# A change to a kernel

A Trainium2 kernel in raw Bass. Each change is traced through the code before it is run; then its result is given, and at the end why.

## The inputs

From the reference program:

~~~python
D_MODEL = 2048
BATCH = 1
SEQ = 256
DEPTH = 1
D_RNN = 2048
N_RNN_BLOCKS = 8
RNN_BLOCK = D_RNN // N_RNN_BLOCKS
CONV_WIDTH = 4
LRU_C = 8.0
N_Q_HEADS = 32
N_KV_HEADS = 4
HEAD_DIM = 64
Q_GROUP = N_Q_HEADS // N_KV_HEADS
WINDOW = 128
ATTN_BLOCK = 128
ROPE_THETA = 10000.0
D_FF = 4 * D_MODEL
RMS_EPS = 1e-6
NEG_INF = -1e30
IN_SPLITS = (D_RNN, D_RNN, N_Q_HEADS * HEAD_DIM, N_KV_HEADS * HEAD_DIM, N_KV_HEADS * HEAD_DIM, D_MODEL, D_MODEL)
IN_OFFSETS = tuple(int(o) for o in np.cumsum(IN_SPLITS)[:-1])
D_IN = int(sum(IN_SPLITS))
Q_CHUNK = 128
A_CONFIGS = ((128, 1), (512, 4), (2048, 16))
N_A_GROUPS = len(A_CONFIGS)
A_HEADS_PER_GROUP = 4
A_HEADS = N_A_GROUPS * A_HEADS_PER_GROUP
A_BLOCK = 128
B_HEADS = 8
MOBA_BLOCK = 256
MOBA_TOPK = 3
C_KV_HEADS = 3
C_GROUP = 4
C_HEADS = C_KV_HEADS * C_GROUP
CMP_STRIDE = 16
CMP_LEN = 2 * CMP_STRIDE
CMP_HIDDEN = 128
SLC_BLOCK = 64
SLC_TOPN = 16
WIN = 512
FORCE_SCORE = 1e9
N_HEADS = A_HEADS + B_HEADS + C_HEADS
def setup_inputs(seed=0):
    out = dict(first_inputs(seed))
    for name, value in second_inputs(seed + 1).items():
        if name != "x":
            out[name + "_2"] = value
    return out
def setup_inputs(seed=0):
    import zlib
    import numpy as np
    out = dict(_drawn_inputs(seed))
    spreads = {}
    factors = {'b_rg_a': 8.0,
     'b_rg_x': 8.0,
     'attn_sinks': 3.353,
     'norm_attn_2': 4.933,
     'conv_b_2': 6.184,
     'norm_mlp_2': 5.65}
    for name, (base, spread) in spreads.items():
        noise = np.random.default_rng([zlib.crc32(name.encode()), seed]).standard_normal(out[name].shape)
        drawn = base * np.exp(spread * noise) if base else spread * noise
        out[name] = __import__('jax').numpy.asarray(drawn.astype(out[name].dtype))
    for name, factor in factors.items():
        out[name] = (out[name] * factor).astype(out[name].dtype)
    return out
~~~

## The kernel

This version passes the check below. Parts that the changes do not touch are left out, as marked.

~~~python
from contextlib import ExitStack
import concourse.bass as bass
import numpy as np
from concourse import mybir
F32 = mybir.dt.float32
F32R = mybir.dt.float32r
I32 = mybir.dt.int32
ALU = mybir.AluOpType
ACT = mybir.ActivationFunctionType
AX = mybir.AxisListType
P = 128
S = 256
D = 2048
NC_D = D // P
EPS = 1e-6
HD = 64
QS = HD ** -0.5
NEG = -1e30
SUB = 16
HALF = SUB // 2
RESET = 200.0
SUB_O = 6
SUB_B = 4
# ... lines 24 to 27 left out
SC = 384
JOB_C, JOB_A, JOB_B = 0, 12, 16
N_CMP = S // 16 - 1
CMP_LEN = 32
KV_C = 3
# ... lines 33 to 38 left out
U0, N_UNITS, T0 = {}, 0, {}
_t = 0
for _name, _n, _ in STREAM:
    U0[_name], T0[_name] = N_UNITS, _t
# ... lines 43 to 52 left out
C_ID, C_ROT, C_FREQ, N_CONST = 0, 128, 256, 257
class Link:
    def __init__(self, eng, sem):
        self.eng, self.sem, self.base, self.i, self.per, self.k = eng, sem, 0, 0, 0, 0
    def begin(self, i, per):
        self.i, self.per, self.k = i, per, 0
    def end(self, trips):
        assert self.k == self.per, f"{self.k} links in the loop"
# ... lines 61 to 70 stand in the diff
    a = t[part:part + n_part, col:col + 1]
    return bass.AP(a.tensor, a.offset, [list(a.ap[0])] + [list(d) for d in dims])
def program(nc, dram):
    with ExitStack() as ctx:
        top = [(nc.sbuf_base + 31) // 32 * 32]
        def place(name, shape, dtype=F32, at=None):
            size = int(np.prod(shape[1:])) * 4
            off = top[0] if at is None else at
            if at is None:
                top[0] += (size + 31) // 32 * 32
            return nc.alloc_sbuf_tensor_at(name, shape, dtype, offset=off)
# ... lines 82 to 86 left out
        KB = 1024
        w_raw = place("w_raw", [P, 2, SUB * P])
        w2 = place("w2", [P, 4, 2, HALF * P], F32R)
        w_hi, w_lo = w2[:, :, 0, :], w2[:, :, 1, :]
        x = place("x", [P, NC_D, S])
        h2 = place("h2", [P, NC_D, 2, S], F32R)
        h_hi, h_lo = h2[:, :, 0, :], h2[:, :, 1, :]
        reg_d = region(64 * KB)
        reg_c = region(16 * KB)
        reg_e = region(16 * KB)
        qy = place("qy", [P, NC_D, S], at=reg_c)
# ... lines 98 to 100 left out
        d2 = place("d2", [P, NC_D, 2, S], F32R, at=reg_d)
        d_hi, d_lo = d2[:, :, 0, :], d2[:, :, 1, :]
# ... lines 103 to 105 left out
        u2 = place("u2", [P, FF1_H, 2, S], F32R, at=reg_d)
        u_hi, u_lo = u2[:, :, 0, :], u2[:, :, 1, :]
        qk2 = place("qk2", [P, 29, S], at=reg_d)
# ... lines 109 to 134 left out
        sb2 = place("sb2", [P, 2, 3, SC], at=reg_e)
# ... lines 136 to 141 stand in the diff
        kt = place("kt", [P, 2, S], at=reg_k)
        sq_sum = place("sq_sum", [P, S], at=reg_k)
# ... lines 144 to 147 left out
        bias_b = place("bias_b", [P, 3, SC], at=reg_k)
# ... lines 149 to 155 stand in the diff
        keys0 = place("keys0", [P, ends + N_CMP], at=tmp_at)
# ... lines 157 to 159 left out
        sinks = place("sinks", [P, 32])
# ... lines 161 to 166 left out
        pos_i = place("pos_i", [P, S], I32, at=reg_c)
        pos = place("pos", [P, S], at=reg_c + KB)
# ... lines 169 to 173 left out
        bias_rows = nc.dram_tensor("bias_rows", (32, P, 512), F32, kind="Internal").ap()
        bias_line = nc.dram_tensor("bias_line", (32, 512), F32, kind="Internal").ap()
        PS = ctx.enter_context(nc.psum_tensor("PS", [P, 8, 512], F32))
        def sem(name):
# ... lines 178 to 183 stand in the diff
        w_landed = [sem(f"w_landed{s}") for s in range(2)]
        hi_ready = sem("hi_ready")
        lo_ready = sem("lo_ready")
        half_done = sem("half_done")
        acc_free = sem("acc_free")
        low_ready = sem("low_ready")
        tap_ready = sem("tap_ready")
        gelu_ready = sem("gelu_ready")
        sq_ready = sem("sq_ready")
        ss_step = sem("ss_step")
        sums_ready = sem("sums_ready")
        std_ready = sem("std_ready")
# ... lines 196 to 201 stand in the diff
        table_ready = sem("table_ready")
# ... lines 203 to 274 left out
        def units_done(u):
            return 4 + 2 * u + 2
        block = ctx.enter_context(nc.Block())
        @block.sync
        def _(sp):
# ... lines 280 to 335 left out
            for g in range(4):
                own = slice(4 * g, 4 * g + 4)
                sp.wait_ge(x_new, 32 + 4 * g + 4)
                sp.dma_start(dram["out"][:, own, :], qy[:, own, :]).then_inc(out_stored, 16)
            sp.wait_ge(out_stored, 64)
# ... lines 341 to 346 stand in the diff
            def add_squares(norm):
                n = NC_D * norm
                pool.wait_ge(sums_ready, norm)
                pool.wait_ge(sq_ready, n + 1)
                pool.tensor_copy(sq_sum[:], tmp[0][:, 0:S]).then_inc(ss_step, 1)
                def add(c, s):
                    pool.wait_ge(sq_ready, n + c + 1)
                    pool.wait_ge(ss_step, 2 + n + c)
                    pool.tensor_tensor(sq_sum[:], sq_sum[:], tmp[s][:, 0:S], ALU.add).then_inc(ss_step, 1)
# ... lines 356 to 448 left out
        def _(pe):
            pe.sem_inc(half_done, 4)
            pe.sem_inc(t1_ready, 2)
# ... lines 452 to 460 stand in the diff
                        if ready:
# ... lines 462 to 469 stand in the diff
                                       rhs[:, k0 + k, 0, :], start=False, stop=stop and k == n - 1)
                else:
                    pe.wait_ge(lo_ready, 4 + 2 * u + hf + 1)
                    for k in range(n):
                        if ready:
                            pe.wait_ge(ready[0], ready[1] + k0 + k + 1)
                        w0, w1 = (w[:, 2 * s + hf, k * P:(k + 1) * P] for w in (w_hi, w_lo))
                        r = rhs[:, k0 + k]
                        last = stop and k == n - 1
                        acc = PS[:, bank, 0:S]
                        pe.matmul(acc, w0, r[:, 0, :], start=start and k == 0, stop=False)
# ... lines 481 to 501 stand in the diff
            def product2(name, n, rhs, ready, subs=SUB):
                n0, n1 = split_sizes(subs)
                def pair(i):
                    for s in range(2):
                        pe.wait_ge(acc_free, T0[name] + 2 * i + s + 1)
                        for part in range(2):
                            u = U0[name] + 4 * i + 2 * s + part
                            follow = ready if isinstance(i, int) and s == 0 else None
# ... lines 510 to 514 left out
            def pair_v(name, i, first, odd):
# ... lines 516 to 521 left out
                for s in range(2):
                    for hf in range(2):
                        pe.wait_ge(lo_ready, 4 + 2 * (U0[name] + 2 * i + s) + hf + 1)
                        for k in range(HALF // 2):
                            w0, w1 = (w[:, 2 * s + hf, k * S:(k + 1) * S] for w in (w_hi, w_lo))
                            c = HALF * s + HALF // 2 * hf + k
                            for th in range(2):
# ... lines 529 to 532 left out
                                mm = pe.matmul(acc, a1, w0, start=False, stop=c == NC_D - 1)
                        mm.then_inc(half_done, 1)
            def sum_features(norm):
                if norm == 0:
                    pe.wait_ge(ss_step, 2 + NC_D)
                    pe.matmul(PS[:, 7, 0:S], ones[:], sq_sum[:], start=True, stop=True).then_inc(sums_ready, 1)
                    return
# ... lines 540 to 545 stand in the diff
                if c == 0:
                    pe.wait_ge(std_ready, norm)
                    pe.wait_ge(ss_step, 2 + NC_D * norm)
# ... lines 549 to 556 stand in the diff
                for hx in range(4):
                    s, hf = hx // 2, hx % 2
                    u = U0["RG"] + 2 * bh + s
                    pe.wait_ge(lo_ready, 4 + 2 * u + hf + 1)
                    pe.wait_ge(rg_evac, 4 * bh + hx + 1)
                    for b in range(2):
                        for m in range(2):
                            acc = PS[:, 2 * hf + b, m * S:(m + 1) * S]
                            for kk in range(2):
                                sub = (b * 2 + m) * 2 + kk
                                w0, w1 = (w[:, 2 * s + hf, sub * P:(sub + 1) * P] for w in (w_hi, w_lo))
                                r0, r1 = (r[:, 8 * bh + 4 * hf + 2 * b + kk, :] for r in (d_hi, d_lo))
                                pe.matmul(acc, w0, r0, start=kk == 0, stop=False)
                                pe.matmul(acc, w0, r1, start=False, stop=False)
# ... lines 571 to 576 stand in the diff
                pe.matmul(PS[:, 6 + s, 0:S], rot_t, tmp[s][:, 0:S], start=True, stop=True).then_inc(rot_ready, 1)
            def rotate_mid(i, s):
                if not (isinstance(i, int) and s == 0):
# ... lines 580 to 643 left out
# ... lines 644 to 658 stand in the diff
            for j in range(CMP_LEN):
                for br in range(2):
                    lo, up = HD * br, HD * br + HD
                    mm = pe.matmul(PS[:, 2 + br, 0:KV_C * N_CMP], cw1[lo:up, j, :],
# ... lines 663 to 855 left out
        def run_pairs(eng, name, trips, body, peel=False, link=None, per=0):
# ... lines 857 to 872 left out
        def _(act):
            link = Link(act, act_link)
# ... lines 875 to 885 stand in the diff
                n, off = (n0, 0) if hf == 0 else (n1, n0)
                if hf == 0:
                    act.wait_ge(w_landed[s], 16 * pair + 16)
                act.wait_ge(half_done, 4 * pair + 2 * s + hf + 1)
                act.activation(w_hi[:, 2 * s + hf, 0:n * P], w_raw[:, s, off * P:(off + n) * P], ACT.Copy)\
                    .then_inc(hi_ready, 1)
            def unit_hi(pair, s, subs):
                if subs:
                    half_hi(pair, s, 0, subs)
                    half_hi(pair, s, 1, subs)
            def next_hi(pair, s, subs, hf=None):
                at = (pair, 1) if s == 0 else (pair + 1, 0)
                for k in (0, 1) if hf is None else (hf,):
# ... lines 899 to 960 stand in the diff
                for mat in range(2):
                    u, pair = U0["RG"] + 2 * bh + mat, U0["RG"] // 2 + bh
                    next_hi(pair, mat, SUB)
                    for hf in range(2):
                        act.wait_ge(half_done, 4 + 2 * u + hf + 1)
# ... lines 966 to 1055 left out
            def body(i, n):
                for s in range(2):
                    c = 2 * i + s
                    next_hi(U0["MR"] // 2 + i, s, n)
                    act.wait_ge(acc_free, T0["MR"] + c + 1)
                    act.activation(tmp[s][:, 0:S], gates[:, c, :], ACT.Sigmoid).then_inc(sg_ready, 1)
                    act.activation(h_hi[:, c, :], qy[:, c, :], ACT.Copy).then_inc(ya_hi, 1)
            run_pairs(act, "MR", 8, body)
            def body(i, n):
                for s in range(2):
                    c = 2 * i + s
                    next_hi(U0["MA"] // 2 + i, s, n)
                    act.wait_ge(acc_free, T0["MA"] + c + 1)
                    act.activation(tmp[s][:, 0:S], gates[:, NC_D + c, :], ACT.Sigmoid).then_inc(sg_ready, 1)
                    act.wait_ge(mix_ready, c + 1)
                    act.activation(d_hi[:, c, :], tmp[4 + s][:, 0:S], ACT.Copy).then_inc(mix_hi, 1)
# ... lines 1072 to 1096 stand in the diff
                n_u += FF1_H
                if hx == 0:
                    act.wait_ge(rows_mm, 1)
                    act.activation(rows[:], PS[0:32, 2:6, :], ACT.Copy).then_inc(rows_ready, 1)
                def body(i, n):
                    for s in range(2):
                        c, name = 2 * i + s, f"DN{hx}"
                        pair = U0[name] // 2 + 2 * i + s
                        next_hi(pair, 0, n)
# ... lines 1106 to 1124 stand in the diff
                    act.wait_ge(acc_free, 2 + T0["C2"] + c + 1)
# ... lines 1126 to 1289 left out
                    def body(i, n):
                        for s in range(2):
                            pair = U0["FD0"] // 2 + 2 * i + s
                            next_hi(pair, 0, DN2_SUB)
                            next_hi(pair, 1, n if s else DN2_SUB)
# ... lines 1295 to 1297 left out
                    def body(i, n):
                        for s in range(2):
                            pair = U0["FD1"] // 2 + 2 * i + s
                            next_hi(pair, 0, DN2_SUB)
                            next_hi(pair, 1, n if s else DN2_SUB)
                            square_x("FD1", 2 * i + s, s)
                            act.activation(qy[:, 2 * i + s, :], x[:, 2 * i + s, :], ACT.Identity,
                                           scale=pcol("norm_final_2", 2 * i + s)).then_inc(out_scaled, 1)
# ... lines 1306 to 1309 left out
        def _(dve):
            link = Link(dve, dve_link)
            tt, ts, stt = dve.tensor_tensor, dve.tensor_scalar, dve.scalar_tensor_tensor
            dve.memset(ones[:], 1.0)
            dve.memset(eps[:], EPS)
            for credit, n in [(lo_ready, 4), (xr_ready, 2), (lru_pre, 2), (rope_done, 2), (yr_ready, 2), (s1_read, 2),
                              (o1_free, 1), (s2_read, 2), (o2_free, 1), (u_ready, 2), (h_ready, 4)]:
# ... lines 1317 to 1334 stand in the diff
                slot = 2 * s + hf
                dve.wait_ge(hi_ready, 4 * pair + 2 * s + hf + 1)
                tt(w_lo[:, slot, 0:n * P], w_raw[:, s, off * P:(off + n) * P],
                   w_hi[:, slot, 0:n * P].bitcast(F32), ALU.subtract).then_inc(lo_ready, 1)
            def next_lo(pair, s, subs, hf=None):
                at = (pair, 1) if s == 0 else (pair + 1, 0)
                for k in (0, 1) if hf is None else (hf,):
                    if subs:
                        half_lo(*at, k, subs)
            def merge(out, s):
                return dve.tensor_reduce(out, PS[:, s, :].rearrange("p (a b) -> p b a", a=2), AX.X, ALU.add)
            n_norm, n_h, n_b = [0], [0], [0]
            rstd = tmp[3][:, 0:S]
            def inverse_deviation(out=rstd):
                n_norm[0] += 1
# ... lines 1350 to 1427 stand in the diff
            link(ts(lam[:, 3, :], lam[:, 2, :], 2.0, None, ALU.add))
# ... lines 1429 to 1441 left out
            c2 = float(np.float32(np.round((TWO_PI - c1) * 2 ** 21) / 2 ** 21))
# ... lines 1443 to 1448 stand in the diff
                link(ts(ang[:, 1, :], ang[:, 0, :], 1 / TWO_PI, turn, ALU.mult, ALU.add))
# ... lines 1450 to 1643 left out
            def body(i, n):
                for s in range(2):
                    c = 2 * i + s
                    next_lo(U0["O"] // 2 + i, s, n)
# ... lines 1648 to 1667 stand in the diff
                        link(stt(tmp[s][:, 0:S], tmp[s][:, 0:S], 0.0, rstd, ALU.max, ALU.mult))
# ... lines 1669 to 1672 left out
                def body(i, n):
                    for s in range(2):
# ... lines 1675 to 1678 left out
                        dve.wait_ge(half_done, units_done(2 * pair + 1))
                        if hx:
                            link(tt(qy[:, c, :], PS[:, s, 0:S], qy[:, c, :], ALU.add))
                            tt(qy[:, c, :], PS[:, s, S:2 * S], qy[:, c, :], ALU.add).then_inc(acc_free, 1)
# ... lines 1683 to 1689 stand in the diff
                    for s in range(2):
                        next_lo(U0[name] // 2 + i, s, n if s else subs_of[name])
                run_pairs(dve, name, pairs_of[name], body)
            def project(name, i, s, n, out):
# ... lines 1694 to 1700 stand in the diff
            for c in range(9, 12):
                project("C2", c // 2, c % 2, SUB, tmp[(4, 5, 0)[c - 9]][:, 0:S])
# ... lines 1703 to 1866 left out
                def body(i, n):
                    for s in range(2):
                        c = 2 * i + s
                        pair = U0[name] // 2 + 2 * i + s
                        next_lo(pair, 0, subs_of[name])
                        next_lo(pair, 1, n if s else subs_of[name])
                        dve.wait_ge(half_done, units_done(2 * pair + 1))
                        link(tt(x[:, c, :], PS[:, s, S:2 * S], x[:, c, :], ALU.add))
                        tt(x[:, c, :], PS[:, s, 0:S], x[:, c, :], ALU.add).then_inc(acc_free, 1)
# ... lines 1876 to 1923 left out
    const = np.zeros((P, N_CONST), np.float32)
    const[:, C_ID:C_ID + P] = np.eye(P)
    for m in range(P):
        first = m % HD < HD // 2
# ... lines 1928 to 1939 left out
    for var, valid in enumerate([(dist >= 0) & (dist <= 128), (dist >= 0) & (dist % 4 == 0),
                                 (dist >= 0) & (dist % 16 == 0), dist >= 0]):
# ... lines 1942 to 1948 left out
    def units(w, subs=SUB):
# ... lines 1950 to 1979 left out
    for hx in range(2):
# ... lines 1981 to 2009 left out
    for hx in range(2):
# ... lines 2011 to 2021 left out
    dram = {k: nc.dram_tensor(f"in_{k}", v.shape, mybir.dt.from_np(v.dtype), kind="ExternalInput").ap()
            for k, v in arrays.items()}
# ... lines 2024 to 2028 left out
~~~

## The check

Each version is built for the chip and then run in the instruction-level simulator with its race detector on. The run must end, and the outputs must be finite and agree with the reference within bounds. A version can fail by a data race, a semaphore race, a deadlock, NaN or inf, wrong values, a read of memory that it has not written, or a refusal by the build. The simulator fills memory that was never written with NaN and refuses most reads of bytes that still belong to an earlier tile.

## Change 1, to the kernel above

~~~diff
--- before.py
+++ after.py
@@ -61,10 +61,14 @@
         self.base, self.i, self.per, self.k = self.base + trips * self.per, 0, 0, 0
     def flush(self):
         self.base, self.k = self.base + self.k, 0
-    def __call__(self, ins):
+    def mark(self, ins):
         self.k += 1
         ins.then_inc(self.sem, 1)
-        self.eng.wait_ge(self.sem, self.base + self.i * self.per + self.k)
+        return self.base + self.i * self.per + self.k
+    def wait(self, value):
+        self.eng.wait_ge(self.sem, value)
+    def __call__(self, ins):
+        self.wait(self.mark(ins))
 def split_sizes(n):
     return (n // 2 + n % 2, n // 2)
 def windows(t, part, n_part, col, dims):
@@ -136,6 +140,7 @@
         bias_a = place("bias_a", [P, 3, SC], at=reg_e + 9 * KB + 256)
         sbc = place("sbc", [P, 2, 2, N_CMP], at=reg_e + 14 * KB)
         cmask = place("cmask", [P, 2, 2, N_CMP], at=reg_e + 14 * KB + 256)
+        x_sq = place("x_sq", [P, NC_D, S], at=reg_d)
         f2 = place("f2", [P, NC_D, 2, S], F32R, at=reg_c)
         f_hi, f_lo = f2[:, :, 0, :], f2[:, :, 1, :]
         reg_k = region(5 * KB)
@@ -149,7 +154,8 @@
         par = place("par", [P, N_PARAM])
         const = place("const", [P, N_CONST])
         ones = place("ones", [P, P])
-        tmp = [place(f"tmp{j}", [P, 264]) for j in range(6)]
+        tmp_all = place("tmp", [P, 6, 264])
+        tmp = [tmp_all[:, j, :] for j in range(6)]
         k2s = tmp[0:3]
         ends = N_CMP + S
         tmp_at = top[0] - 6 * ((264 * 4 + 31) // 32 * 32)
@@ -178,6 +184,7 @@
             return ctx.enter_context(nc.semaphore(name))
         def pcol(name, c, width=1):
             return par[:, bass.ds(PARAM_COLS[name] + c, width)]
+        par_landed = sem("par_landed")
         small_landed = sem("small_landed")
         x_landed = [sem(f"x_landed{k}") for k in range(4)]
         late_landed = sem("late_landed")
@@ -196,6 +203,7 @@
         hv_ready = sem("hv_ready")
         h_hi_ready = sem("h_hi_ready")
         h_ready = sem("h_ready")
+        gain_scaled = sem("gain_scaled")
         branch_scaled = sem("branch_scaled")
         x_new = sem("x_new")
         rows_mm = sem("rows_mm")
@@ -341,6 +349,10 @@
         @block.gpsimd
         def _(pool):
             pool.sem_inc(ss_step, 2)
+            pool.wait_ge(x_landed[3], 16)
+            pool.dma_start(const[:], dram["const"]).then_inc(small_landed, 16)
+            pool.dma_start(pos_i[:], dram["pos"].partition_broadcast(P)).then_inc(small_landed, 16)
+            pool.dma_start(sinks[:], dram["sinks"].partition_broadcast(P)).then_inc(small_landed, 16)
             def free_last_square(norm):
                 pool.wait_ge(sums_ready, norm + 1)
                 pool.sem_inc(ss_step, 1)
@@ -452,9 +464,8 @@
             pe.sem_inc(o1_ready, 2)
             pe.sem_inc(o2_ready, 2)
             pe.sem_inc(s2_ready, 2)
-            pe.wait_ge(small_landed, 64)
             pe.wait_ge(setup_done, 1)
-            def half_unit(u, s, hf, n, bank, rhs, k0, start, stop, ready=None, wide=True, norm=None):
+            def half_unit(u, s, hf, n, bank, rhs, k0, start, stop, ready=None, wide=True):
                 if wide:
                     pe.wait_ge(hi_ready, 2 * u + hf + 1)
                     for k in range(n):
@@ -462,8 +473,6 @@
                             pe.wait_ge(ready[0], ready[1] + k0 + k + 1)
                         pe.matmul(PS[:, bank, :], w_hi[:, 2 * s + hf, k * P:(k + 1) * P],
                                   rhs[:, k0 + k].rearrange("p a b -> p (a b)"), start=start and k == 0, stop=False)
-                        if norm is not None:
-                            add_square(norm, k0 + k)
                     pe.wait_ge(lo_ready, 4 + 2 * u + hf + 1)
                     for k in range(n):
                         mm = pe.matmul(PS[:, bank, S:2 * S], w_lo[:, 2 * s + hf, k * P:(k + 1) * P],
@@ -481,21 +490,55 @@
                         pe.matmul(acc, w0, r[:, 1, :], start=False, stop=False)
                         mm = pe.matmul(acc, w1, r[:, 0, :], start=False, stop=last)
                 mm.then_inc(half_done, 1)
-            def product(name, n, rhs, mid=None, peel=False, subs=SUB, ready=None, norm=None, first=0, wide=True):
+            def first_pair(name, rhs, ready, norm):
+                u, pair = U0[name], [(0, 0), (1, 1)]
+                pe.wait_ge(acc_free, T0[name] + 2)
+                def follow(k):
+                    if norm is not None:
+                        add_square(norm, k)
+                    pe.wait_ge(ready[0], ready[1] + k + 1)
+                def high(s, hf, k):
+                    c = HALF * hf + k
+                    pe.matmul(PS[:, s, :], w_hi[:, 2 * s + hf, k * P:(k + 1) * P], rhs[:, c].rearrange("p a b -> p (a b)"),
+                              start=c == 0, stop=False)
+                def low_part(s, hf, k):
+                    c = HALF * hf + k
+                    return pe.matmul(PS[:, s, S:2 * S], w_lo[:, 2 * s + hf, k * P:(k + 1) * P], rhs[:, c, 0, :],
+                                     start=False, stop=c == NC_D - 1)
+                pe.wait_ge(hi_ready, 2 * u + 3)
+                for k in range(HALF):
+                    follow(k)
+                    for s in range(2):
+                        high(s, 0, k)
+                pe.wait_ge(lo_ready, 4 + 2 * u + 3)
+                for s in range(2):
+                    for k in range(HALF):
+                        mm = low_part(s, 0, k)
+                mm.then_inc(half_done, 1)
+                pe.wait_ge(hi_ready, 2 * u + 4)
+                pe.wait_ge(lo_ready, 4 + 2 * u + 4)
+                for k in range(HALF):
+                    follow(HALF + k)
+                    for s in range(2):
+                        high(s, 1, k)
+                        mm = low_part(s, 1, k)
+                mm.then_inc(half_done, 3)
+            def product(name, n, rhs, mid=None, peel=False, subs=SUB, ready=None, norm=None, first=0, wide=True, joint=False):
                 n0, n1 = split_sizes(subs)
                 def pair(i):
                     for s in range(2):
                         u = U0[name] + 2 * i + s
                         pe.wait_ge(acc_free, T0[name] + 2 * i + s + 1)
                         follow = ready if isinstance(i, int) and s == 0 else None
-                        norm_here = norm if follow and norm == 2 else None
-                        half_unit(u, s, 0, n0, s, rhs, 0, True, False, follow, wide, norm_here)
+                        half_unit(u, s, 0, n0, s, rhs, 0, True, False, follow, wide)
                         if mid is not None:
                             mid(i, s)
-                        half_unit(u, s, 1, n1, s, rhs, n0, False, True, follow, wide, norm_here)
+                        half_unit(u, s, 1, n1, s, rhs, n0, False, True, follow, wide)
                         if norm == 5 and follow:
                             sum_features(norm)
-                if peel or ready:
+                if joint:
+                    first_pair(name, rhs, ready, norm)
+                elif peel or ready:
                     pair(0)
                 with pe.Fori(1 if peel or ready else first, n // 2) as i:
                     pair(i)
@@ -540,6 +583,8 @@
                 pe.wait_ge(ss_step, 2 + NC_D * (norm + 1) - 1)
                 pe.wait_ge(std_ready, norm)
                 pe.matmul(PS[:, 7, 0:S], ones[:], sq_sum[:], start=True, stop=False)
+                if norm in (1, 3):
+                    keep_busy(4, d_hi[:, 0, 0:P], d2[:, 0].rearrange("p a b -> p (a b)"))
                 pe.wait_ge(sq_ready, NC_D * (norm + 1))
                 pe.matmul(PS[:, 7, 0:S], ones[:], tmp[1][:, 0:S], start=False, stop=True).then_inc(sums_ready, 1)
             def add_square(norm, c):
@@ -549,8 +594,13 @@
                 pe.wait_ge(sq_ready, NC_D * norm + c + 1)
                 mm = pe.matmul(PS[:, 7, 0:S], ones[:], tmp[c % 2][:, 0:S], start=c == 0, stop=c == NC_D - 1)
                 mm.then_inc(ss_step if c < NC_D - 1 else sums_ready, 1)
+            def keep_busy(n, a, b):
+                for _ in range(n):
+                    pe.matmul(PS[:, 6, :], a, b, start=True, stop=True)
             sum_features(0)
-            product("X", 16, h2, ready=(h_ready, 4))
+            pe.wait_ge(hi_ready, 1)
+            keep_busy(10, w_hi[:, 0, 0:P], w_hi[:, 0, 0:2 * S])
+            product("X", 16, h2, ready=(h_ready, 4), joint=True)
             pe.wait_ge(acc_free, 2 + T0["Q"])
             with pe.Fori(0, 2) as bh:
                 pe.wait_ge(xr_lo, 8 * bh + 8)
@@ -571,6 +621,7 @@
                                 mm = pe.matmul(acc, w1, r0, start=False, stop=kk == 1)
                     mm.then_inc(half_done, 1)
             pe.wait_ge(rg_evac, 2 + 8)
+            pe.wait_ge(small_landed, 48)
             def rotate(c, s):
                 pe.wait_ge(acc_free, 2 + T0["Q"] + c + 1)
                 pe.wait_ge(rope_done, c + 1)
@@ -644,15 +695,19 @@
             pe.wait_ge(table_ready, 1)
             for var in range(4):
                 mm = pe.matmul(PS[0:32, 2 + var, :], table[:], onehot[:, var, :], start=True, stop=True)
+                if var < 3:
+                    keep_busy(3, d_hi[:, 0, 0:P], d2[:, 0].rearrange("p a b -> p (a b)"))
             mm.then_inc(rows_mm, 1)
             for hx in range(2):
                 product(f"UP{hx}", 32, h2, ready=None if hx else (h_ready, 4 + NC_D),
-                        norm=None if hx else 2)
+                        norm=None if hx else 2, joint=hx == 0)
                 product2(f"DN{hx}", 16, u2, (u_ready, 2 + FF1_H * hx))
             sum_features(3)
+            keep_busy(16, d_hi[:, 0, 0:P], d2[:, 0].rearrange("p a b -> p (a b)"))
             for c in range(NC_D):
                 add_square(4, c)
-            product("C2", 12, h2, ready=(h_ready, 4 + 2 * NC_D))
+            keep_busy(12, d_hi[:, 0, 0:P], d2[:, 0].rearrange("p a b -> p (a b)"))
+            product("C2", 12, h2, ready=(h_ready, 4 + 2 * NC_D), joint=True)
             pair_v("VC", 0, True, 0)
             pe.wait_ge(consts2_landed, 64)
             pe.wait_ge(kpe_ready, KV_C)
@@ -875,11 +930,7 @@
             act.sem_inc(acc_free, 2)
             act.sem_inc(rg_evac, 2)
             act.sem_inc(pt1_ready, 2)
-            act.dma_start(par[:], dram["par"]).then_inc(small_landed, 16)
-            act.dma_start(const[:], dram["const"]).then_inc(small_landed, 16)
-            act.dma_start(pos_i[:], dram["pos"].partition_broadcast(P)).then_inc(small_landed, 16)
-            act.dma_start(sinks[:], dram["sinks"].partition_broadcast(P)).then_inc(small_landed, 16)
-            act.wait_ge(small_landed, 64)
+            act.dma_start(par[:], dram["par"]).then_inc(par_landed, 16)
             act.wait_ge(setup_done, 1)
             def half_hi(pair, s, hf, subs):
                 n0, n1 = split_sizes(subs)
@@ -899,62 +950,76 @@
                     if subs:
                         half_hi(*at, k, subs)
             n_sq, n_norm, n_hv, n_x = [0], [0], [0], [0]
-            def squares(first):
-                for k in range(4 if first else 1):
-                    with act.Fori(2 * k if first else 0, 2 * k + 2 if first else NC_D // 2) as i:
-                        for s in range(2):
-                            c = 2 * i + s
-                            if not first:
-                                act.wait_ge(x_new, n_x[0] + c + 1)
-                            act.wait_ge(ss_step, n_sq[0] + c + 1)
-                            if first:
-                                act.wait_ge(x_landed[k], 16)
-                            act.activation(tmp[s][:, 0:S], x[:, c, :], ACT.Square).then_inc(sq_ready, 1)
-                n_sq[0] += NC_D
-                n_x[0] += 0 if first else NC_D
-            def squares_and_hi(gain):
+            def squares():
                 with act.Fori(0, NC_D // 2) as i:
                     for s in range(2):
                         c = 2 * i + s
+                        act.wait_ge(x_new, n_x[0] + c + 1)
                         act.wait_ge(ss_step, n_sq[0] + c + 1)
-                        act.wait_ge(x_new, n_x[0] + c + 1)
-                        act.activation(h_hi[:, c, :], x[:, c, :], ACT.Identity, scale=pcol(gain, c)).then_inc(h_hi_ready, 1)
                         act.activation(tmp[s][:, 0:S], x[:, c, :], ACT.Square).then_inc(sq_ready, 1)
                 n_sq[0] += NC_D
                 n_x[0] += NC_D
+            def squares_and_hi(gain):
+                for i in range(NC_D // 2):
+                    act.wait_ge(x_new, n_x[0] + 2 * i + 2)
+                    for c in (2 * i, 2 * i + 1):
+                        act.activation(h_hi[:, c, :], x[:, c, :], ACT.Identity, scale=pcol(gain, c)).then_inc(h_hi_ready, 1)
+                    for c in (2 * i, 2 * i + 1):
+                        act.wait_ge(ss_step, n_sq[0] + c + 1)
+                        act.activation(tmp[c % 2][:, 0:S], x[:, c, :], ACT.Square).then_inc(sq_ready, 1)
+                n_sq[0] += NC_D
+                n_x[0] += NC_D
+            def branch_square(c, s):
+                act.wait_ge(ss_step, n_sq[0] + c + 1)
+                act.activation(tmp[s][:, 0:S], qy[:, c, :], ACT.Square).then_inc(sq_ready, 1)
+            def branch_gain(gain, c):
+                act.activation(qy[:, c, :], qy[:, c, :], ACT.Identity, scale=pcol(gain, c)).then_inc(gain_scaled, 1)
             def deviation():
                 act.wait_ge(sums_ready, n_norm[0] + 1)
                 act.activation(tmp[2][:, 0:S], PS[:, 7, 0:S], ACT.Sqrt, bias=eps[:, 0:1], scale=1.0 / D)\
                     .then_inc(std_ready, 1)
                 n_norm[0] += 1
-            def round_h():
+            def round_h(gain):
                 with act.Fori(0, NC_D // 4) as i:
                     for s in range(4):
                         c = 4 * i + s
                         act.wait_ge(hv_ready, n_hv[0] + c + 1)
-                        act.activation(h_hi[:, c, :], tmp[(4, 5, 0, 1)[s]][:, 0:S], ACT.Copy).then_inc(h_hi_ready, 1)
+                        act.activation(h_hi[:, c, :], tmp[(4, 5, 0, 1)[s]][:, 0:S], ACT.Identity, scale=pcol(gain, c))\
+                            .then_inc(h_hi_ready, 1)
                 n_hv[0] += NC_D
+            act.preload_act_table(ACT.Sqrt)
+            for k in range(4):
+                act.wait_ge(x_landed[k], 16)
+                own = slice(4 * k, 4 * k + 4)
+                act.activation(x_sq[:, own, :], x[:, own, :], ACT.Square).then_inc(sq_ready, 4)
+            n_sq[0] += NC_D
+            unit_hi(0, 0, SUB)
+            deviation()
+            unit_hi(0, 1, SUB)
+            act.wait_ge(par_landed, 16)
+            round_h("norm_mix_pre")
             act.wait_ge(lam_exp_in, 1)
             act.activation(lam[:, 2, :], lam[:, 1, :], ACT.Exp).then_inc(lam_exp, 1)
-            act.preload_act_table(ACT.Sqrt)
-            squares(True)
-            deviation()
-            unit_hi(0, 0, SUB)
-            round_h()
             def conv_hi(c):
                 act.wait_ge(xr_ready, 2 + c + 1)
                 act.activation(d_hi[:, c, :], xr[:, c, :], ACT.Copy).then_inc(xr_hi, 1)
-            def body(i, n):
+            def body(i, first=False, last=False):
                 for s in range(2):
                     c, pair = 2 * i + s, U0["X"] // 2 + i
-                    next_hi(pair, s, n)
-                    if not isinstance(i, int) or i + s:
+                    if not first or s:
                         conv_hi(c - 1)
+                    if not last or s == 0:
+                        half_hi(pair + 1, s, 0, SUB)
                     act.wait_ge(acc_free, 2 + T0["X"] + c + 1)
                     act.wait_ge(xr_ready, c + 1)
                     act.activation(tmp[2 + s][:, 0:S], tmp[s][:, 3:3 + S], ACT.Identity, scale=pcol("conv_w", 4 * c + 3),
                                    bias=pcol("conv_b", c)).then_inc(tap_ready, 1)
-            run_pairs(act, "X", 8, body, peel=True)
+                    if not last or s == 0:
+                        half_hi(pair + 1, s, 1, SUB)
+            body(0, first=True)
+            with act.Fori(1, 7) as i:
+                body(i)
+            body(7, last=True)
             conv_hi(NC_D - 1)
             act.preload_act_table(ACT.Sigmoid)
             with act.Fori(0, 2) as bh:
@@ -1072,25 +1137,37 @@
             run_pairs(act, "MA", 8, body)
             act.preload_act_table(ACT.Sqrt)
             act.wait_ge(ya_lo, NC_D)
-            def body(i, n):
+            with act.Fori(0, 7) as i:
                 for s in range(2):
                     c = 2 * i + s
-                    next_hi(U0["O"] // 2 + i, s, n)
+                    next_hi(U0["O"] // 2 + i, s, SUB)
                     act.wait_ge(acc_free, 2 + T0["O"] + c + 1)
-                    act.wait_ge(ss_step, n_sq[0] + c + 1)
-                    act.activation(tmp[s][:, 0:S], qy[:, c, :], ACT.Square).then_inc(sq_ready, 1)
-            run_pairs(act, "O", 8, body)
+                    branch_square(c, s)
+                    branch_gain("norm_mix_post", c)
+            next_hi(U0["O"] // 2 + 7, 0, SUB)
+            act.wait_ge(acc_free, 2 + T0["O"] + 15)
+            branch_square(14, 0)
+            branch_gain("norm_mix_post", 14)
+            next_hi(U0["O"] // 2 + 7, 1, SUB)
+            next_hi(U0["UP0"] // 2, 0, SUB)
+            act.wait_ge(acc_free, 2 + T0["O"] + 16)
+            branch_square(15, 1)
             n_sq[0] += NC_D
             deviation()
+            branch_gain("norm_mix_post", 15)
             squares_and_hi("norm_mlp_pre")
             n_u = 0
             for hx in range(2):
                 def body(i, n):
                     for s in range(2):
                         c, name = 2 * i + s, f"UP{hx}"
-                        next_hi(U0[name] // 2 + i, s, n)
-                        if hx == 0 and s == 0 and isinstance(i, int) and i == 0:
+                        first = hx == 0 and isinstance(i, int) and i == 0
+                        if not first:
+                            next_hi(U0[name] // 2 + i, s, n)
+                        elif s == 0:
+                            next_hi(U0[name] // 2, 1, n, 0)
                             deviation()
+                            next_hi(U0[name] // 2, 1, n, 1)
                         act.wait_ge(relu_ready, n_u + c + 1)
                         act.activation(u_hi[:, c, :], tmp[s][:, 0:S], ACT.Square).then_inc(u_hi_ready, 1)
                 run_pairs(act, f"UP{hx}", FF1_H // 2, body, peel=hx == 0)
@@ -1106,19 +1183,23 @@
                         next_hi(pair, 1, n)
                         if hx:
                             act.wait_ge(acc_free, 2 + T0[name] + c + 1)
-                            act.wait_ge(ss_step, n_sq[0] + c + 1)
-                            act.activation(tmp[s][:, 0:S], qy[:, c, :], ACT.Square).then_inc(sq_ready, 1)
+                            branch_square(c, s)
+                            branch_gain("norm_mlp_post", c)
                 run_pairs(act, f"DN{hx}", 8, body)
             n_sq[0] += NC_D
             deviation()
-            squares(False)
+            next_hi(U0["C2"] // 2, 0, SUB)
+            squares()
             deviation()
-            round_h()
+            round_h("norm_attn_2")
             def splits(name, n):
                 with act.Fori(0, n) as i:
                     for s in range(2):
                         next_hi(U0[name] // 2 + i, s, SUB)
-            splits("C2", 4)
+            next_hi(U0["C2"] // 2, 1, SUB)
+            with act.Fori(1, 4) as i:
+                for s in range(2):
+                    next_hi(U0["C2"] // 2 + i, s, SUB)
             for c in range(8, 12):
                 next_hi(U0["C2"] // 2 + c // 2, c % 2, SUB)
                 if c > 8:
@@ -1317,18 +1398,19 @@
                 dve.sem_inc(credit, n)
             link(dve.memset(tmp[0][:, 0:3], 0.0))
             dve.sem_inc(setup_done, 1)
-            dve.wait_ge(small_landed, 64)
+            dve.wait_ge(par_landed, 16)
             lm = pcol("lru_lambda", 0, NC_D)
             link(ts(lam[:, 0, :], lm, -1.0, None, ALU.mult))
             tt(lam[:, 1, :], lam[:, 0, :], lm, ALU.min).then_inc(lam_exp_in, 1)
-            def add_x(c, buf):
-                dve.wait_ge(sq_ready, c + 1)
-                dve.wait_ge(ss_step, 2 + c)
-                tt(sq_sum[:], sq_sum[:], buf[:, 0:S], ALU.add).then_inc(ss_step, 1)
-            dve.wait_ge(sq_ready, 1)
-            dve.tensor_copy(sq_sum[:], tmp[0][:, 0:S]).then_inc(ss_step, 1)
-            for c in range(1, NC_D):
-                add_x(c, tmp[c % 2])
+            dve.wait_ge(sq_ready, 8)
+            link(tt(x_sq[:, 0:4, :], x_sq[:, 0:4, :], x_sq[:, 4:8, :], ALU.add))
+            dve.wait_ge(sq_ready, 12)
+            link(tt(x_sq[:, 0:4, :], x_sq[:, 0:4, :], x_sq[:, 8:12, :], ALU.add))
+            link(tt(x_sq[:, 0:2, :], x_sq[:, 0:2, :], x_sq[:, 2:4, :], ALU.add))
+            dve.wait_ge(sq_ready, 16)
+            link(tt(x_sq[:, 12:14, :], x_sq[:, 12:14, :], x_sq[:, 14:16, :], ALU.add))
+            link(tt(x_sq[:, 0:2, :], x_sq[:, 0:2, :], x_sq[:, 12:14, :], ALU.add))
+            tt(sq_sum[:], x_sq[:, 0, :], x_sq[:, 1, :], ALU.add).then_inc(ss_step, NC_D)
             def half_lo(pair, s, hf, subs):
                 n0, n1 = split_sizes(subs)
                 n, off = (n0, 0) if hf == 0 else (n1, n0)
@@ -1350,78 +1432,114 @@
                 dve.wait_ge(std_ready, n_norm[0])
                 link(dve.reciprocal(out, tmp[2][:, 0:S]))
                 link.flush()
-            def normalise(gain, with_first_unit=False):
+            rstd_twice = windows(tmp[3], 0, P, 0, [[0, 2], [1, S]])
+            def normalise(gain, mid=None):
                 inverse_deviation()
-                bufs = [tmp[k][:, 0:S] for k in (4, 5, 0, 1)]
-                def scaled(c, s):
-                    dve.wait_ge(h_ready, n_h[0] + c + 1)
-                    stt(bufs[s], x[:, c, :], pcol(gain, c), rstd, ALU.mult, ALU.mult).then_inc(hv_ready, 1)
-                def lo(c, s):
-                    dve.wait_ge(h_hi_ready, n_h[0] + c + 1)
-                    tt(h_lo[:, c, :], bufs[s], h_hi[:, c, :].bitcast(F32), ALU.subtract).then_inc(h_ready, 1)
+                bufs = [4, 0]
+                def scaled(p, b):
+                    dve.wait_ge(h_ready, n_h[0] + 2 * p + 2)
+                    tt(windows(tmp[bufs[b]], 0, P, 0, [[264, 2], [1, S]]), x[:, bass.ds(2 * p, 2), :], rstd_twice, ALU.mult)\
+                        .then_inc(hv_ready, 2)
+                def lo(p, b):
+                    for s in range(2):
+                        c = 2 * p + s
+                        dve.wait_ge(h_hi_ready, n_h[0] + c + 1)
+                        stt(h_lo[:, c, :], tmp[bufs[b] + s][:, 0:S], pcol(gain, c), h_hi[:, c, :].bitcast(F32),
+                            ALU.mult, ALU.subtract).then_inc(h_ready, 1)
                 scaled(0, 0)
                 scaled(1, 1)
-                if with_first_unit:
-                    half_lo(0, 0, 0, SUB)
-                    half_lo(0, 0, 1, SUB)
-                with dve.Fori(0, NC_D // 4 - 1) as i:
-                    for s in range(4):
-                        scaled(4 * i + s + 2, (s + 2) % 4)
-                        lo(4 * i + s, s)
-                for c in range(NC_D - 4, NC_D):
-                    if c + 2 < NC_D:
-                        scaled(c + 2, (c + 2) % 4)
-                    lo(c, c % 4)
+                lo(0, 0)
+                scaled(2, 0)
+                lo(1, 1)
+                if mid:
+                    mid()
+                with dve.Fori(1, 3) as i:
+                    for b in range(2):
+                        scaled(2 * i + b + 1, 1 - b)
+                        lo(2 * i + b, b)
+                scaled(7, 1)
+                lo(6, 0)
+                lo(7, 1)
                 n_h[0] += NC_D
                 dve.wait_ge(h_ready, 4 + n_h[0])
             def gain_lo(c, lo, hi, gain):
                 dve.wait_ge(h_hi_ready, n_h[0] + c + 1)
                 stt(lo[:, c, :], x[:, c, :], pcol(gain, c), hi[:, c, :].bitcast(F32), ALU.mult, ALU.subtract)\
                     .then_inc(h_ready, 1)
-            def add_branch(gain, next_gain=None):
+            def add_branch(next_gain=None):
                 inverse_deviation()
-                def scaled(c):
-                    stt(qy[:, c, :], qy[:, c, :], pcol(gain, c), rstd, ALU.mult, ALU.mult).then_inc(branch_scaled, 1)
-                def add(c):
-                    dve.wait_ge(branch_scaled, n_b[0] + c + 1)
-                    tt(x[:, c, :], x[:, c, :], qy[:, c, :], ALU.add).then_inc(x_new, 1)
+                def scaled(p):
+                    dve.wait_ge(gain_scaled, n_b[0] + 2 * p + 2)
+                    own = bass.ds(2 * p, 2)
+                    tt(qy[:, own, :], qy[:, own, :], rstd_twice, ALU.mult).then_inc(branch_scaled, 2)
+                def add(p):
+                    dve.wait_ge(branch_scaled, n_b[0] + 2 * p + 2)
+                    own = bass.ds(2 * p, 2)
+                    tt(x[:, own, :], x[:, own, :], qy[:, own, :], ALU.add).then_inc(x_new, 2)
+                def lo(p):
+                    for s in range(2):
+                        if next_gain:
+                            gain_lo(2 * p + s, h_lo, h_hi, next_gain)
                 scaled(0)
-                scaled(1)
-                add(0)
-                with dve.Fori(0, NC_D // 2 - 1) as i:
-                    for s in range(2):
-                        scaled(2 * i + s + 2)
-                        add(2 * i + s + 1)
-                        if next_gain:
-                            gain_lo(2 * i + s, h_lo, h_hi, next_gain)
-                add(NC_D - 1)
                 if next_gain:
-                    gain_lo(NC_D - 2, h_lo, h_hi, next_gain)
-                    gain_lo(NC_D - 1, h_lo, h_hi, next_gain)
+                    add(0)
+                    with dve.Fori(0, NC_D // 2 - 1) as p:
+                        scaled(p + 1)
+                        lo(p)
+                        add(p + 1)
+                    lo(NC_D // 2 - 1)
                     n_h[0] += NC_D
+                else:
+                    with dve.Fori(0, NC_D // 2 - 1) as p:
+                        scaled(p + 1)
+                        add(p)
+                    add(NC_D // 2 - 1)
                 n_b[0] += NC_D
-            normalise("norm_mix_pre", True)
+            def first_lo():
+                half_lo(0, 0, 1, SUB)
+                for hf in range(2):
+                    half_lo(0, 1, hf, SUB)
+            half_lo(0, 0, 0, SUB)
+            normalise("norm_mix_pre", first_lo)
             link(dve.memset(tmp[0][:, 0:3], 0.0))
             link(dve.memset(tmp[1][:, 0:3], 0.0))
             link.flush()
             def conv_lo(c):
                 dve.wait_ge(xr_hi, c + 1)
                 tt(d_lo[:, c, :], xr[:, c, :], d_hi[:, c, :].bitcast(F32), ALU.subtract).then_inc(xr_lo, 1)
-            def body(i, n):
+            def merge_x(c, s):
+                dve.wait_ge(half_done, units_done(U0["X"] + c))
+                merge(tmp[s][:, 3:3 + S], s).then_inc(acc_free, 1)
+            def body(i, first=False, last=False):
+                if first:
+                    merge_x(0, 0)
+                    merge_x(1, 1)
                 for s in range(2):
-                    c = 2 * i + s
-                    next_lo(U0["X"] // 2 + i, s, n)
+                    c, pair = 2 * i + s, U0["X"] // 2 + i
                     pad, t2 = tmp[s], tmp[2 + s][:, 0:S]
-                    dve.wait_ge(half_done, units_done(U0["X"] + c))
-                    merge(pad[:, 3:3 + S], s).then_inc(acc_free, 1)
-                    if not isinstance(i, int) or i + s:
+                    w = [pcol("conv_w", 4 * c + k) for k in range(3)]
+                    if not first:
+                        merge_x(c, s)
+                    if not last or s == 0:
+                        half_lo(pair + 1, s, 0, SUB)
+                    dve.wait_ge(tap_ready, c + 1)
+                    tap2 = link.mark(stt(t2, pad[:, 2:2 + S], w[2], t2, ALU.mult, ALU.add))
+                    if not first or s:
                         conv_lo(c - 1)
-                    dve.wait_ge(tap_ready, c + 1)
-                    w = [pcol("conv_w", 4 * c + k) for k in range(3)]
-                    link(stt(t2, pad[:, 2:2 + S], w[2], t2, ALU.mult, ALU.add))
-                    link(stt(t2, pad[:, 1:1 + S], w[1], t2, ALU.mult, ALU.add))
+                    link.wait(tap2)
+                    tap1 = link.mark(stt(t2, pad[:, 1:1 + S], w[1], t2, ALU.mult, ALU.add))
+                    if not last or s == 0:
+                        half_lo(pair + 1, s, 1, SUB)
+                    link.wait(tap1)
                     stt(xr[:, c, :], pad[:, 0:S], w[0], t2, ALU.mult, ALU.add).then_inc(xr_ready, 1)
-            run_pairs(dve, "X", 8, body, peel=True, link=link, per=4)
+            link.begin(0, 4)
+            body(0, first=True)
+            with dve.Fori(1, 7) as i:
+                link.begin(i, 4)
+                body(i)
+            link.begin(7, 4)
+            body(7, last=True)
+            link.end(8)
             conv_lo(NC_D - 1)
             next_lo(U0["RG"] // 2, 0, SUB)
             dve.wait_ge(lam_exp, 1)
@@ -1443,6 +1561,7 @@
             c3 = float(np.float32(TWO_PI - c1 - c2))
             magic = 1.5 * 2 ** 23
             edge = 3.1415925
+            dve.wait_ge(small_landed, 48)
             link(dve.tensor_copy(pos[:], pos_i[:]))
             link(ts(ang[:, 0, :], pos[:], const[:, C_FREQ:C_FREQ + 1], None, ALU.mult))
             for dst, turn in ((2, 0.0), (3, 0.25)):
@@ -1648,20 +1767,30 @@
                     dve.wait_ge(half_done, units_done(U0["O"] + c))
                     merge(qy[:, c, :], s).then_inc(acc_free, 1)
             run_pairs(dve, "O", 8, body)
-            add_branch("norm_mix_post", "norm_mlp_pre")
+            next_lo(U0["UP0"] // 2, 0, SUB)
+            add_branch("norm_mlp_pre")
             n_u = 0
             for hx in range(2):
                 def up_part(c, s):
                     dve.wait_ge(u_hi_ready, n_u + c + 1)
                     tt(u_lo[:, c, :], tmp[4 + s][:, 0:S], u_hi[:, c, :].bitcast(F32), ALU.subtract).then_inc(u_ready, 1)
                 def body(i, n):
-                    for s in range(2):
-                        c, name = 2 * i + s, f"UP{hx}"
-                        next_lo(U0[name] // 2 + i, s, n)
-                        if hx == 0 and s == 0 and isinstance(i, int) and i == 0:
-                            inverse_deviation()
+                    name = f"UP{hx}"
+                    first = hx == 0 and isinstance(i, int) and i == 0
+                    def merge_up(c, s):
                         dve.wait_ge(half_done, units_done(U0[name] + c))
                         merge(tmp[s][:, 0:S], s).then_inc(acc_free, 1)
+                    if first:
+                        next_lo(U0[name] // 2, 1, n, 0)
+                        merge_up(0, 0)
+                        merge_up(1, 1)
+                        next_lo(U0[name] // 2, 1, n, 1)
+                        inverse_deviation()
+                    for s in range(2):
+                        c = 2 * i + s
+                        if not first:
+                            next_lo(U0[name] // 2 + i, s, n)
+                            merge_up(c, s)
                         if not isinstance(i, int) or i + s:
                             up_part(c - 1, 1 - s)
                         dve.wait_ge(acc_free, 2 + T0[name] + c + 1)
@@ -1683,7 +1812,8 @@
                         else:
                             merge(qy[:, c, :], s).then_inc(acc_free, 1)
                 run_pairs(dve, f"DN{hx}", 8, body, link=link if hx else None, per=2)
-            add_branch("norm_mlp_post")
+            add_branch()
+            next_lo(U0["C2"] // 2, 0, SUB)
             normalise("norm_attn_2")
             def splits(name):
                 def body(i, n):
@@ -1694,7 +1824,12 @@
                 next_lo(U0[name] // 2 + i, s, n)
                 dve.wait_ge(half_done, units_done(U0[name] + 2 * i + s))
                 merge(out, s).then_inc(acc_free, 1)
-            with dve.Fori(0, 4) as i:
+            next_lo(U0["C2"] // 2, 1, SUB, 0)
+            for c in range(2):
+                dve.wait_ge(half_done, units_done(U0["C2"] + c))
+                merge(qk2[:, 20 + c, :], c).then_inc(acc_free, 1)
+            next_lo(U0["C2"] // 2, 1, SUB, 1)
+            with dve.Fori(1, 4) as i:
                 for s in range(2):
                     project("C2", i, s, SUB, qk2[:, bass.ds(20 + 2 * i + s, 1), :].rearrange("p a b -> p (a b)"))
             project("C2", 4, 0, SUB, qk2[:, 28, :])
~~~

### Trace

1. Inventory, in diff order.
- `Link` gains `mark` and `wait`. `x_sq` (16 KiB) is placed at `reg_d`. The six `tmp` tiles become slices of one [P,6,264] tile.
- New semaphores are `par_landed` and `gain_scaled`. Three loads move to gpsimd, all on `small_landed`.
- PE gains `first_pair` (banks 0 and 1) and `keep_busy` (bank 6). Its small wait becomes 48 and moves.
- ACT: `x_sq` squares, `branch_square`/`branch_gain`, a reordered `squares_and_hi`, a new X body, and moved `next_hi` calls.
- DVE: tree sum, paired `normalise` and `add_branch`, new X, UP0 and C2 starts.

2. Space and `tmp`. 264*4 = 1056 = 33*32, so six tiles took 6336 bytes, and one tile takes 6336 (198*32). `tmp_at` still names the start. `windows` slices an AP, so `a.offset` carries j*264. Dims `[[264,2],[1,S]]` from tmp[4] reach tmp[5], and from tmp[0] reach tmp[1]. `rstd_twice` uses step 0 only as a source, and all its later dims step inside the partition.

3. Small loads. `par` alone adds 16 to `par_landed`. DVE waits 16 before `lm`, and ACT waits 16 before `round_h`. Three gpsimd DMAs total 48. PE waits 48 before `rotate`, and DVE waits 48 before `pos_i`. The wait is for the full total, so early partial completions of a sharing DMA cannot pass it. ACT lost its own wait; its uses of `sinks` are left out, so that ordering cannot be read directly.

4. First norm. ACT adds 4 per group to `sq_ready`: 4, 8, 12, 16. DVE at 8 adds chunks 0-3 and 4-7, at 12 adds 8-11, folds to two, and at 16 folds 12-15 and adds them. All sixteen chunks are counted once. Each intermediate is linked. The last op adds 16 to `ss_step`; with Pool's 2 that is 18, which is what `2 + NC_D` in `sum_features(0)` waits for. The old form also made 16 increments. `x_sq` overlaps `d2`, but `conv_hi` writes only after `xr_ready`, which follows the norm.

5. `first_pair` for X. `hi_ready` goes (0,0,0)=1, (0,0,1)=2, (0,1,0)=3, (0,1,1)=4. PE waits for 3, then reads slots 0 and 2. `lo_ready` reaches 7 after `half_lo(0,1,0)`; PE waits 4+0+3 = 7. `half_done` goes 4, 5, 8. Slot 0 refill needs 5; slots 1, 2 and 3 need 6, 7 and 8. When 5 is posted, slot 2 is not released. `units_done(0)` = 6 and `units_done(1)` = 8 are both met only at 8. `acc_free` wait T0+2 covers both banks.

6. Can normalise and `first_pair` block each other? DVE does `scaled(0)`, `scaled(1)`, `lo(0)`, `scaled(2)`, `lo(1)`, `first_lo`, then the loop. `first_lo` needs `hi_ready` 4, which ACT posts before `round_h`. PE's `follow` needs only `h_ready`. Buffer reuse: `scaled(2)` waits for 6 = initial 4 plus `lo(0)`'s two. Middle trip i=2: `scaled(5,1)`, `lo(4,0)`, `scaled(6,0)`, `lo(5,1)`. Tail: `scaled(7,1)`, `lo(6,0)`, `lo(7,1)`. ACT's `(4,5,0,1)` matches. No cycle. ACT applies the gain in `round_h`, and DVE subtracts that from `tmp*gain`, so h is complete.

7. X body. Trip 0 converts (1,0) and (1,1); ACT needs `half_done` 5..8, present. Trip 1, c=2: (2,0,0) needs 9 = unit 2 half 0; unit 2 uses slots filled in trip 0, and its `acc_free` wait is 3, given by `merge_x(0,0)`. At c=3, (2,1,0) needs 11, which unit 3 half 0 posts. Last trip: c=14 converts (8,0), c=15 nothing; RG's `next_*` starts at (8,1). No unit is skipped or repeated.
`link` makes two marks per s, so 4 per trip; `end(8)` finds k=4. `tap1` waits for `tap2`, and the `xr` op for `tap1`. ACT rewrites tmp[2+s] only after `xr_ready` c+1, which means the op for c-2 is complete.

8. O to UP0. `next_hi(O+7,1)` converts (UP0,0), and `next_hi(UP0,0)` converts (UP0,1), waiting for O's last unit. DVE mirrors this before `add_branch`. `branch_square(c)` is issued first and reads `qy[:, c, :]`; `branch_gain(c)` then reads the same `qy[:, c, :]` and overwrites it in place, both on ACT. `gain_scaled` reaches 16 after O and 32 after DN1; DVE waits `n_b+2p+2`, at most 16 and 32. The gain for c=15 is posted after `deviation`, which needs nothing from `add_branch`.

9. Could the `squares_and_hi` interleaving deadlock? For pair p, ACT needs `add_square` up to 2p-3 done before its h_hi. PE's `add_square(2p-3)` follows `h_ready` for 2p-4. DVE's `lo` for it comes earlier. At k=8 PE needs `lo_ready` for unit 1, done before `add_branch`. The chain advances.

10. UP0 first pair. ACT converts (p+1,0) half 0, runs `deviation`, then half 1. DVE takes half 0, merges both, takes half 1, and inverts. The merges overwrite tmp[0] and tmp[1], the square buffers; they wait for the final `half_done`, posted by a matmul later than every `add_square`, and MATMULs complete in program order. `merge_up(2,0)` follows `up_part(0)`, whose `u_hi_ready` wait shows ACT has read tmp[0].

11. C2. (C2,1) is converted by ACT after `deviation` and by DVE after `add_branch`. Then (C2+1,0) is split around the two merges, and the loop starts at 1. Counts continue. Squares for norm 4 need `x_new` n_x=16 onwards; `add` posts 2 per pair.

12. `keep_busy`. Before X it reads 512 columns of w_hi slot 0 after `hi_ready` 1; half a slot is 1024 columns. In norms 1 and 3 it reads `d2[:,0]`, written as the mix and then as `u2[:,0]`. Near the table it precedes any `u_hi` write. Before C2, the `qk2` merges begin at chunk 20 (20 KiB), clear of the first 2 KiB. Bank 6 is apart from accumulating bank 7 and the row banks 2..5, so its `start=True` clears no open group. Loads into `reg_d` around C2 are in lines left out.

13. Weighing. No printed line yields a fault. The riskiest new access is `first_pair`'s shared release of slots and banks with 1 then 3 increments; it is closed by `mm.then_inc(half_done, 3)` following every remaining read. The residual risk is unseen consumers of `small_landed`, `sinks` or `reg_d`. The forecast is a pass.

Verdict before the run: it passes the check (chance of passing: 82 in 100).

### Result

The version read memory that it had not written, or went out of bounds.

~~~text
RuntimeError: Attempt to read data for sbuf tensor d2_56 (id: 13) accessed memory that's potentially conflicting with
  - u2_59 (line 85, 
~~~

## Trying a fix

The message says that a read through `d2` met bytes that `u2` has since written; line 85 belongs to the `u2` entry, and the rest is cut. Both tiles start at `reg_d`. `UP0` and `UP1` write `u2`, and afterwards change 1 lets PE read `d2[:, 0]` in `sum_features(3)`, in `keep_busy(16, ...)` and in `keep_busy(12, ...)`. The reads of norm 1 and beside the table precede every `u2` write. A repair needs written bytes under their own name, unchanged until C2. Naming `u2` would rest on unseen loads into `reg_d`, and `h2` is rewritten before the last call. `w_hi` slot 0 holds the first half unit of C2 from `hi_ready` `2 * U0["C2"] + 1` until `first_pair` posts `half_done`, so it serves all three.

~~~diff
--- before.py
+++ after.py
@@ -584,6 +584,9 @@
                 pe.wait_ge(std_ready, norm)
                 pe.matmul(PS[:, 7, 0:S], ones[:], sq_sum[:], start=True, stop=False)
-                if norm in (1, 3):
+                if norm == 1:
                     keep_busy(4, d_hi[:, 0, 0:P], d2[:, 0].rearrange("p a b -> p (a b)"))
+                elif norm == 3:
+                    pe.wait_ge(hi_ready, 2 * U0["C2"] + 1)
+                    keep_busy(4, w_hi[:, 0, 0:P], w_hi[:, 0, 0:2 * S])
                 pe.wait_ge(sq_ready, NC_D * (norm + 1))
                 pe.matmul(PS[:, 7, 0:S], ones[:], tmp[1][:, 0:S], start=False, stop=True).then_inc(sums_ready, 1)
@@ -704,8 +707,8 @@
                 product2(f"DN{hx}", 16, u2, (u_ready, 2 + FF1_H * hx))
             sum_features(3)
-            keep_busy(16, d_hi[:, 0, 0:P], d2[:, 0].rearrange("p a b -> p (a b)"))
+            keep_busy(16, w_hi[:, 0, 0:P], w_hi[:, 0, 0:2 * S])
             for c in range(NC_D):
                 add_square(4, c)
-            keep_busy(12, d_hi[:, 0, 0:P], d2[:, 0].rearrange("p a b -> p (a b)"))
+            keep_busy(12, w_hi[:, 0, 0:P], w_hi[:, 0, 0:2 * S])
             product("C2", 12, h2, ready=(h_ready, 4 + 2 * NC_D), joint=True)
             pair_v("VC", 0, True, 0)
~~~

No printed PE read of `d2` is left after `u2` is written. The new wait cannot close a cycle: ACT converts C2's unit 0 in the last DN1 trip before it squares chunk 15, which norm 3 awaits anyway. Slot 0 is refilled only after `first_pair` posts `half_done`, and its 512 columns lie inside the 1024 of a half unit. The risk is a later fault that this stop hid, in the new C2 start or in left-out lines. Chance of passing: 83 in 100.

The patched version passed the check.

The run confirms that no refused read remains with slot 0 of `w_hi` as operand; the patched version was not run on a chip. The patch cures the fault and keeps all three calls. The call in norm 3 now also waits for C2's first half unit. The try says that `h2` is rewritten before the last call. In fact `normalise` rewrites it after norm 4's `sums_ready`, which PE posts just before that call, and nothing printed orders the two. `h2` was thus unfit because its rewrite could meet the read. That ACT converts it in the last DN1 trip rests on `run_pairs`, whose body is left out. The hunks were run only together, so none is proven alone.

## Why change 1 failed

The deciding rule comes from the check: most reads of bytes that another tile has since written are refused, even if they hold data, and a plain matmul's read of its operands is one of these. Before the change, none of the three filler calls existed, so nothing printed read `d2` after the UP products. The sum went to bank 7 and the filler to bank 6, so no value was at stake. On the printed lines only the checker objects; no chip run was made.

The trace in hindsight. Step 12 went wrong. It states that the operand in norms 1 and 3 is "written as the mix and then as `u2[:,0]`", which is the failure itself, and then moves on to whether `qk2` reaches the bytes. It assumed that initialised bytes may be read under any name, and never asked whether a read through `d2` is allowed once `u2` has written them.

The printed lines were enough: `d2` and `u2` both `at=reg_d`, and the UP and DN products between norm 1 and norm 3, which step 12 treated alike. Its finding for the table calls holds, since they precede any `u_hi` write and the patched version keeps them on `d2`.

Step 12 also says that "half a slot is 1024 columns"; by `w2`'s shape a whole slot, which holds half a unit, is `HALF * P` = 1024 columns, and the 512 columns read still lie inside it. Step 13's "No printed line yields a fault" is false for the same reason as step 12. The recounted semaphore values in steps 4 to 7 stand.

To carry over. When a change adds reads of convenient data, such as filler matmuls, check at each call site which name last wrote those bytes among tensors whose bytes overlap. Harmless values and a discarded result do not satisfy this checker.
